# A change to a kernel

A Trainium2 kernel in raw Bass. Each change is traced through the code before it is run; then its result is given, and at the end why.

## The inputs

From the reference program:

~~~python
D_MODEL = 1024
BATCH = 1
SEQ = 1024
DEPTH = 1
DEC_BATCH = 8
DEC_SEQ = 8
PAST_LEN = 8192
PAGE_SIZE = 128
GDN_HEADS = 4
GDN_DK = 128
GDN_DV = 128
CONV_W = 4
GDN_CHUNK = 64
MLA_HEADS = 4
Q_LORA = 256
KV_LORA = 256
QK_NOPE = 128
QK_ROPE = 64
V_DIM = 128
ROPE_THETA = 10000.0
QBLK = 128
N_EXPERTS = 64
TOP_K = 8
N_GROUPS = 8
TOPK_GROUPS = 4
D_EXPERT = 256
D_SHARED = 256
ROUTED_SCALE = 2.5
EXPERT_BLOCK = 128
PLE_DIM = 256
EPS = 1e-6
GDN_QK_W = GDN_HEADS * GDN_DK
GDN_V_W = GDN_HEADS * GDN_DV
CONV_CH = 2 * GDN_QK_W + GDN_V_W
MLA_V_W = MLA_HEADS * V_DIM
MIX_WIDTH = GDN_V_W + MLA_V_W
MLA_Q_W = MLA_HEADS * (QK_NOPE + QK_ROPE)
MLA_SCALE = (QK_NOPE + QK_ROPE) ** -0.5
IN_SIZES = (CONV_CH, GDN_V_W, GDN_HEADS, GDN_HEADS, Q_LORA, KV_LORA, QK_ROPE)
IN_SPLITS = [int(s) for s in np.cumsum(IN_SIZES)[:-1]]
IN_WIDTH = int(sum(IN_SIZES))
kernel_name = 'hybrid_gdn_mla_moe_ple_step'
~~~

The reference program's inputs, by name, type and shape:

~~~text
x_prompt: float32 [1, 1024, 1024]
x_sample: float32 [8, 8, 1024]
p_prompt: float32 [1, 1, 1024, 256]
p_sample: float32 [1, 8, 8, 256]
cache_ckv: float32 [1, 640, 128, 256]
cache_krope: float32 [1, 640, 128, 64]
state_gdn: float32 [1, 8, 4, 128, 128]
state_conv: float32 [1, 8, 3, 1536]
page_table: int32 [8, 64]
g_mix: float32 [1, 1024]
w_in: float32 [1, 1024, 2632]
gdn_conv_w: float32 [1, 4, 1536]
gdn_a_log: float32 [1, 4]
gdn_dt_bias: float32 [1, 4]
gdn_norm: float32 [1, 128]
mla_g_q: float32 [1, 256]
mla_w_uq: float32 [1, 256, 768]
mla_g_kv: float32 [1, 256]
mla_w_uk: float32 [1, 256, 4, 128]
mla_w_uv: float32 [1, 256, 4, 128]
w_out: float32 [1, 1024, 1024]
g_ffn: float32 [1, 1024]
w_router: float32 [1, 1024, 64]
router_bias: float32 [1, 64]
w_exp_gate: float32 [1, 64, 1024, 256]
w_exp_up: float32 [1, 64, 1024, 256]
w_exp_down: float32 [1, 64, 256, 1024]
w_sh_gate: float32 [1, 1024, 256]
w_sh_up: float32 [1, 1024, 256]
w_sh_down: float32 [1, 256, 1024]
g_ple: float32 [1, 1024]
w_ple_gate: float32 [1, 1024, 1024]
w_ple_proj: float32 [1, 256, 1024]
g_final: float32 [1024]
~~~

## The kernel

This version passes the check below. Parts that the changes do not touch are left out, as marked.

~~~python
from collections import namedtuple
from contextlib import ExitStack
import numpy as np
import concourse.bass as bass
from concourse import mybir
F32 = mybir.dt.float32
I32 = mybir.dt.int32
ALU = mybir.AluOpType
ACT = mybir.ActivationFunctionType
AX_X = mybir.AxisListType.X
P = 128
D = 1024
KD = D // P
TP = 8
# ... lines 15 to 17 left out
H = 4
# ... lines 19 to 21 left out
RO = 64
ZW, LW, TW = H * DK, 2 * R, RO + 2 * H
# ... lines 24 to 27 left out
MLA_SCALE = float(DK + RO) ** -0.5
# ... lines 29 to 76 left out
def tiles(eng, n, body, first=0):
# ... lines 78 to 83 left out
def part(area, at, *shape):
    n = int(np.prod(shape))
    ap = area[:, at:at + n]
    if len(shape) == 2:
        return ap.rearrange("p (a b) -> p a b", a=shape[0])
    if len(shape) == 4:
        return ap.rearrange("p (a b c e) -> p a b c e", a=shape[0], b=shape[1], c=shape[2])
    if len(shape) == 3:
        return ap.rearrange("p (a b c) -> p a b c", a=shape[0], b=shape[1])
    return ap
def early_parts(early):
    W, half = DK + RO, RO // 2
    return {
# ... lines 97 to 102 left out
        "lt": part(early, 4288, 2, LW + RO),
# ... lines 104 to 113 left out
    at = area[:, CHUNK * (1 - u):CHUNK * (2 - u)]
# ... lines 115 to 117 left out
    def part(at, *shape):
        ap = area[:, at:at + int(np.prod(shape))]
        if len(shape) == 2:
            return ap.rearrange("p (a n) -> p a n", a=shape[0])
        if len(shape) == 3:
            return ap.rearrange("p (a b n) -> p a b n", a=shape[0], b=shape[1])
        return ap
# ... lines 125 to 128 left out
def phase_gdn(nc, d):
# ... lines 130 to 138 left out
    with ExitStack() as st, Semaphores(nc) as s:
# ... lines 140 to 142 left out
        LR = LW + RO
# ... lines 144 to 194 left out
        S = c.sb("p2_S", W4)
# ... lines 196 to 315 left out
        with nc.Block() as block:
            @block.sync
            def _(sp):
# ... lines 319 to 328 left out
                def load_ahead():
# ... lines 330 to 334 left out
                    for i, t in enumerate((TP, 0)):
                        sp.dma_start(at["lt"][:, i], d["nat"][t, :, ZW:ZW + LW + RO]).then_inc(ahead_in, 16)
# ... lines 337 to 345 left out
                    for n, page in enumerate(ids):
# ... lines 347 to 393 left out
            def _(pe):
# ... lines 395 to 406 left out
                def nat(p, n, first, last):
# ... lines 408 to 417 left out
                    for k in range(first, last):
                        i = pe.matmul(bank[:, 0:w], uT[:, k], wn[:, k, at:at + w], start=(k == 0), stop=(k == KD - 1),
                                      skip_group_check=True)
# ... lines 421 to 436 left out
                def raw(t):
# ... lines 438 to 443 left out
                    for a, bank in enumerate((psQ, psK, psR)):
# ... lines 445 to 538 left out
                def sample_core(t):
                    def by_batch(n, bank, lhs, rhs, cols_of, done):
                        for h in range(H):
                            pe.matmul(bank[:, h], lhs(h), rhs(h), start=True, stop=False, skip_group_check=True)
                            for k in range(SB):
                                cols = slice(ST * k, ST * k + ST)
                                i = pe.matmul(bank[:, h, cols], Ss[:, k, h], cols_of(h)[:, cols],
                                              start=False, stop=(k == SB - 1), skip_group_check=True)
# ... lines 547 to 616 left out
            def _(act):
# ... lines 618 to 624 left out
                def turned_u(p):
                    if p:
                        act.wait_ge(nat_done, 3 * p)
                    for a, bank in enumerate((psA, psB)):
                        act.wait_ge(u_turned, 2 * p + a + 1)
                        act.copy(uT[:, 4 * a:4 * a + 4].rearrange("p k n -> p (k n)"), bank[:]).then_inc(uT_ready, 1)
                def z_out(p):
# ... lines 632 to 634 left out
                    act.copy(zb[:, p % 2, 0:ZW], psB[:, 0:ZW]).then_inc(nat_out, 1)
                def rest_out(p):
                    act.wait_ge(nat_done, 3 * p + 2)
                    act.wait_ge(nat_stored, 16 * p)
                    act.copy(lat[:, LW:LR], psA[:, 0:RO])
                    act.copy(zb[:, p % 2, ZW:ZW + 2 * H], psA[:, RO:RO + 2 * H]).then_inc(nat_out, 1)
                def latents_out(p):
                    act.wait_ge(nat_done, 3 * p + 3)
                    act.copy(lat[:, 0:LW], psB[:]).then_inc(nat_out, 1)
# ... lines 644 to 655 left out
                def squares(t):
# ... lines 657 to 660 left out
                    for a, (bank, squared) in enumerate(((psQ, qn), (psK, kn))):
# ... lines 662 to 673 left out
                def turned(t):
                    act.wait_ge(pe_turned_kb, t + 1)
                    act.copy(kbT[:], psR[:]).then_inc(act_kbT, 1)
                def level(t, l):
# ... lines 678 to 681 left out
                    act.copy(all_heads(Wm[:, l % 2], l, 0), psW[:].rearrange("p h n -> p (h n)")[:, 0:H * HALF]
                             .rearrange("p (b n) -> p b n", n=1 << l)).then_inc(act_W, 1)
                    if l >= 2:
                        act.wait_ge(pe_TT, turned_TT(t, l - 1))
                        act.copy(all_heads(X[:, 1], l - 1, 1), all_heads(psV, l - 1, 1)).then_inc(act_TT, 1)
# ... lines 687 to 689 left out
                def v_new(t):
                    act.wait_ge(pe_v_new, t + 1)
                    act.copy(vn[:], psV[:]).then_inc(act_vn, 1)
                def out(t):
# ... lines 694 to 696 left out
                    act.copy(o[:], (psK if t == TP else psV)[:]).then_inc(act_o, 1)
# ... lines 698 to 703 left out
                def out_turned(t):
# ... lines 705 to 707 left out
                    act.copy(oT[:], psR[:]).then_inc(act_oT, 1)
# ... lines 709 to 1009 left out
                    if t is not None:
                        zero(t, 1)
                        zero(t, 2)
                        blocks(t, 1)
                        blocks(t, 2)
                        for l in range(3, LV):
                            blocks(t, l)
                            zero(t, l)
                            if l == 3 and f is not None:
                                gated(f)
                    elif f is not None:
                        gated(f)
                    if f is not None:
                        scaled_k(f)
                        rest(f)
                        pool.wait_ge(dve_LT, f + 1)
                        blocks(f, 0)
                pool.wait_ge(qkv_done, 3 * NT)
                pool.drain()
                for b in range(SB):
                    pool.tensor_scalar(kdb[:, b], kd[:, TP % 2], rows_b[:, b:b + 1], None, ALU.mult).then_inc(s_state_kd, 1)
def phase_latents(nc, d, m):
    phase_attention(nc, d)
def phase_attention(nc, d):
    G, J, PC = 2, JJ, PCC
    NC = NPAGE // PC
    NQ = SLOTS // P
    FAR = 1e30
    HT = H * ST
    KW = KWW
    UN = NC + 1
    NU = G * UN
    N = TP * H
    W = DK + RO
    half = RO // 2
    n_pool = d["cache"].shape[0]
    PAGES = {"sync": range(0, 10), "scalar": range(10, 12), "gpsimd": range(12, 16)}
    DIRECT = len(PAGES["sync"]) + len(PAGES["scalar"])
    ENGINE = {"sync": mybir.EngineType.SP, "scalar": mybir.EngineType.Activation}
    per_tile = (2, 2, 2, 3, 3, 3, 3, 3)
    slot_units = []
    for n in per_tile:
        first = sum(per_tile[:len(slot_units) // H])
        slot_units += [first, None, first + 1, first + 2 if n == 3 else None]
    slot_units += [sum(per_tile)]
    lead = slot_units[-1] + 1
    mix_units = [(lead + 2 * t, lead + 2 * t + 1) if lead + 2 * t < NU + 2 else (None, None) for t in range(NT)]
    def chunk(k):
        if k is None:
            return None
        g, i = k // UN, k % UN
        return g * NC + i if 0 <= k < NU and i < NC else None
    def unit(c):
        return c // NC * UN + c % NC
    ident, order, perm, early, pages = (d["sb_" + n] for n in ("ident", "order", "perm", "early", "pages"))
    area = d["sb_area"]
    extra = d["extra"] = nc.dram_tensor("scratch_extra", (P, 4), I32).ap()
    with d["lent"], ExitStack() as st, Semaphores(nc) as s:
        c = Ctx(nc, st)
        prompt = c.sb("at_prompt", [P, 16896])
        small = c.sb("at_small", [P, 784])
        at = early_parts(early)
        w_uq, w_uk, w_ukT, gq, gkv, cs, lt, sq, cq, \
            ckv, kr, tk, qr, tq, cT = (at[n] for n in (
                "w_uq", "w_uk", "w_ukT", "gq", "gkv", "cs", "lt", "sq", "cq",
                "ckv", "kr", "tk", "qr", "tq", "cT"))
        w_out = part(early, 0, KD, D)
        sg = part(early, 8192, DE)
# ... lines 1078 to 1086 stand in the diff
        om = part(prompt, 15360, 2, H, P)
        s_qn = part(prompt, 11264, H, SR)
        e_base = part(prompt, 11520, 2, E)
        pages_all = part(prompt, 11648, G * NC, J * PC).bitcast(I32)
        none = part(prompt, 13312, NQ, E, 2).bitcast(I32)
        pad = part(prompt, 16640, NQ, 2).bitcast(I32)
        oT = part(prompt, 0, 2, KD, P)
        x = part(prompt, 2048, 2, D)
        g_bc = part(prompt, 4096, D)
        hh = part(prompt, 5120, 2, D)
        w_sh = part(prompt, 7168, KD, 2 * DE)
        w_dn = part(prompt, 11264, 2, D)
        n2 = part(prompt, 13312, 2, D)
        nT = part(prompt, 15360, KD, P)
        w_r = part(prompt, 16384, KD, E)
        zeros = part(prompt, 1024, D)
        late = prompt[:, 3072:4096]
        nb = part(late, 0, E)
        cum = part(late, 64, 2, E)
        past = part(late, 192, E)
        turn_pos = part(late, 256, E)
        eidx = part(late, 320, P)
        key = part(late, 448, E)
        cap = part(late, 512, 2, E)
        posd = part(late, 640, E)[0:E]
        iota = part(late, 704, E // len(TAILS))
        at_n = part(late, 712, 1)
        at_e = part(late, 713, 1)
        done_b = part(late, 714, 1)
        own = part(late, 715, 1)
        pos = part(late, 716, 1)
        first_e = part(late, 717, 1)
        causal = c.sb("at_causal", [P, P])
        w_uv = c.sb("at_w_uv", [P, 2, H * DK])
        mask = c.sb("at_mask", [P, G, SR])
        rows = c.sb("at_rows", [P, G * NC * PC], I32)
        token = c.sb("at_token", [P, NT], I32)
        s_cT = c.sb("at_s_cT", [P, 4, P])
        s_kr = c.sb("at_s_kr", [RO, SR])
        s_V = c.sb("at_s_V", [P, R])
        qg = c.sb("at_qg", [P, G, 2, J, HT])
        qz = c.sb("at_qz", [P, G, 2, J, HT])
        kt, vt = zip(*(cache_parts(area, u) for u in range(2)))
        s_pb = c.sb("at_s_pb", [P, 2, PC * PAGE])
        s_pts = c.sb("at_s_pts", [P, 2, PC, P])
        acc = c.sb("at_acc", [P, R])
        ols = c.sb("at_ols", [P, 2, P])
        s_om = c.sb("at_s_om", [P, H, P])
        bias = c.sb("at_bias", [P, E])
        before = c.sb("at_before", [P, P])
        ones = c.sb("at_ones", [P, P])
        junk = c.sb("at_junk", [P, 8, E])
        entry = c.sb("at_entry", [P, 2, TOPK, 2], I32)
        d8 = c.sb("at_d8", [P, 2, 8], I32)
        lst = c.sb("at_lst", [P, 4], I32)
        rn = part(small, 0, 2, 2)
        mx = part(small, 4, 2)
        rs = part(small, 6, 2)
        eps = part(small, 8, 1)
        mc = part(small, 9, 1)
        den = part(small, 10, 1)
        ss = part(small, 11, 1)
        ws = part(small, 12, 1)
        top = part(small, 16, NU + G)
        nm = part(small, 56, NU)
        corr = part(small, 92, NU)
        sums = part(small, 128, NU)
        gs = part(small, 164, NG)
# ... lines 1155 to 1170 left out
        psS = c.ps("at_psS", [P, TP * P])
# ... lines 1172 to 1205 left out
        c_qrT = s.sem("at_c_qrT")
# ... lines 1207 to 1216 left out
        scored = s.sem("at_scored")
# ... lines 1218 to 1304 left out
        with nc.Block() as block:
            @block.sync
            def _(sp):
                tile = lambda i: TP if i == 0 else i - 1
                def load_tile(i):
# ... lines 1310 to 1315 left out
                    sp.dma_start(lt[:, i % 2], d["nat"][tile(i), :, ZW:ZW + LW + RO]).then_inc(tile_in[i % 2], 16)
# ... lines 1317 to 1356 left out
                for k in range(LAST):
# ... lines 1358 to 1372 left out
                    if k == N - H:
                        sp.wait_ge(p_qrT, TP)
                        sp.wait_ge(c_qrT, TP)
# ... lines 1376 to 1474 left out
            def _(pe):
                def turn_w():
                    for a in range(2):
                        for h in range(H):
                            i = pe.transpose(psS[:, (a * H + h) * P:(a * H + h + 1) * P], w_uk[:, h, a * P:(a + 1) * P], ident[:])
# ... lines 1480 to 1489 left out
                        for k in range(2):
                            i = pe.matmul(bank[:, h, 0:w], w_uq[:, k, h * W:h * W + DK], cT_[:, k, 0:w],
                                          start=(k == 0), stop=(k == 1))
                    i.then_inc(sem, 1)
                def ropes(bank, cT_, i, sem):
                    w_rope = w_uq[:].rearrange("p k (h n) -> p k h n", h=H)[:, :, :, DK:W]
                    for k in range(2):
                        pe.matmul(bank[:, 0:2].rearrange("p a n -> p (a n)").rearrange("p (h n) -> p h n", h=H),
                                  cT_[:, k], w_rope[:, k], start=(k == 0), stop=(k == 1))
                    pe.transpose(bank[0:RO, 2], kr[:, i % 2].rearrange("p a n -> p (a n)"), ident[:]).then_inc(sem, 1)
                def turn_qr(bank, i, sem):
                    for h in range(H):
                        j = pe.transpose(bank[0:RO, h], qr[:, i % 2, h].rearrange("p a n -> p (a n)"), ident[:])
                    j.then_inc(sem, 1)
                def s_latents():
                    turn_latents(psL, 0, sp_turned)
                def s_nope():
                    pe.wait_ge(sc_turned, 1)
                    nope(psL, s_cT, SR, sp_qn)
                def s_ropes():
                    pe.wait_ge(sc_qn, 1)
                    ropes(psL, s_cT, 0, sp_qr)
                def s_absorb():
                    pe.wait_ge(sc_qr, 1)
                    for a in range(2):
                        for h in range(H):
                            i = pe.matmul(psL[:, 2 * a + h // 2, SR * (h % 2):SR * (h % 2) + SR], w_uk[:, h, a * P:(a + 1) * P],
                                          s_qn[:, h], start=True, stop=True)
                    i.then_inc(sp_lat, 1)
                def s_turn_qr():
                    pe.wait_ge(sc_lat, 1)
                    turn_qr(psL, 0, sp_qrT)
                def bank_of(t):
                    return psL if t else psO
                def piece0(t):
                    if t == 1:
                        pe.wait_ge(sc_qrT, 1)
                    if t >= 2:
                        pe.wait_ge(c_qrT, t)
                    turn_latents(bank_of(t), t + 1, p_turned)
                def piece1(t):
                    pe.wait_ge(c_turned, t + 1)
                    nope(bank_of(t), cT, P, p_qn)
                def piece2(t):
                    pe.wait_ge(c_qn, t + 1)
                    ropes(bank_of(t), cT, t + 1, p_qr)
                def piece3(t):
                    pe.wait_ge(c_qr, t + 1)
                    for h in range(H):
                        for a in range(2):
                            i = pe.matmul(bank_of(t)[:, h], w_ukT[:, a, h], cT[:, 2 + a], start=(a == 0), stop=(a == 1))
                    i.then_inc(p_kn, 1)
                def piece4(t):
                    pe.wait_ge(c_kn, t + 1)
                    if t == 0:
                        pe.wait_ge(w_uv_in, 16)
                    for a in range(2):
                        i = pe.matmul(bank_of(t)[:].rearrange("p h n -> p (h n)"), cT[:, 2 + a], w_uv[:, a],
                                      start=(a == 0), stop=(a == 1))
                    i.then_inc(p_v, 1)
                def piece5(t):
                    pe.wait_ge(c_v, t + 1)
                    turn_qr(bank_of(t), t + 1, p_qrT)
                def scores(n):
                    t, h = n // H, n % H
                    if h == 0:
                        pe.wait_ge(c_qrT, t + 1)
                    if t < 4 and n >= 2:
                        pe.wait_ge(p_ready, n - 1)
                    if t >= 4:
                        pe.wait_ge(p_ready, n)
                    at = 512 * (n % 2) if t < 4 else 0
# ... lines 1562 to 1569 stand in the diff
                    if n >= 1:
                        pe.wait_ge(pt_low, n)
                        if high(n - 1):
                            pe.wait_ge(pt_high, high(n - 1))
                    for b in range(n // H + 1):
                        i = pe.transpose(psT[:, b], pb[:, n % 2, b * P:(b + 1) * P], ident[:])
                    i.then_inc(turned, 1)
                def weigh(n):
                    t, h = n // H, n % H
                    pe.wait_ge(pt_low, n + 1)
                    if high(n):
                        pe.wait_ge(pt_high, high(n))
                    if n >= 1:
                        pe.wait_ge(o_out, n)
                    for b in range(t + 1):
                        i = pe.matmul(psO[:, 0], V[:, b, h * DK:(h + 1) * DK], pts[:, n % 2, b], start=(b == 0), stop=(b == t))
                    i.then_inc(o_done, 1)
                def s_score(k):
                    g, c_ = k // UN, chunk(k)
                    if k == 0:
                        pe.wait_ge(sc_qrT, 1)
                        pe.wait_ge(s_zeroed, 1)
                    if k:
                        pe.wait_ge(s_p_ready, k)
                    if c_ is None:
                        for j in range(J):
                            out = ssS[HT * j:HT * (j + 1), 0:SR]
                            pe.matmul(out, qg[:, g, 0, j], s_cT[:, 2, 0:SR], start=True, stop=False, skip_group_check=True)
                            pe.matmul(out, qg[:, g, 1, j], s_cT[:, 3, 0:SR], start=False, stop=False, skip_group_check=True)
                            i = pe.matmul(out, qz[0:RO, g, 0, j], s_kr[:], start=False, stop=True, skip_group_check=True)
                    else:
                        u = c_ % 2
                        if c_ > 0:
                            pe.wait_ge(k_in[u], 16 * DIRECT * (c_ // 2 + u))
                            pe.wait_ge(k_gathered[u], 16 * (J * PC - DIRECT) * (c_ // 2 + u))
                        for a in range(2):
                            for j in range(J):
                                out = ssS[HT * j:HT * (j + 1)].rearrange("p (q w) -> p q w", q=PC)
                                pe.matmul(out, qg[:, g, a, j], kt[u][:, j, :, a * P:(a + 1) * P],
                                          start=(a == 0), stop=False, skip_group_check=True)
                        for a in range(2):
                            for j in range(J):
                                out = ssS[HT * j:HT * (j + 1)].rearrange("p (q w) -> p q w", q=PC)
                                i = pe.matmul(out[:, :, a * PAGE // 2:(a + 1) * PAGE // 2], qz[:, g, a, j], kt[u][:, j, :, R:KW],
                                              start=False, stop=True, skip_group_check=True)
                    i.then_inc(s_scored, 1)
                def s_turn(k):
                    pe.wait_ge(s_p_ready, k + 1)
                    if k:
                        pe.wait_ge(s_added, k)
                    if k == UN:
                        pe.wait_ge(so_out, 1)
                    if chunk(k) is None:
                        i = pe.transpose(ssV[0:SR, 0], s_pb[:, k % 2, 0:SR], ident[:])
                    else:
                        for q in range(PC):
                            i = pe.transpose(ssV[:, q], s_pb[:, k % 2, q * P:(q + 1) * P], ident[:])
                    i.then_inc(s_turned, 1)
                def s_weigh(k):
                    c_ = chunk(k)
                    out = ssV[:, 0:2].rearrange("p a n -> p (a n)")
                    pe.wait_ge(s_pt_ready, k + 1)
                    if c_ is None:
                        for j in range(J):
                            i = pe.matmul(out[HT * j:HT * (j + 1)], s_pts[0:SR, k % 2, 0, HT * j:HT * (j + 1)], s_V[0:SR],
                                          start=True, stop=True, skip_group_check=True)
                    else:
                        if c_ > 0:
                            pe.wait_ge(v_in[c_ % 2], 16 * DIRECT * (c_ // 2 + c_ % 2))
                            pe.wait_ge(v_gathered[c_ % 2], 16 * (J * PC - DIRECT) * (c_ // 2 + c_ % 2))
                        for q in range(PC):
                            for j in range(J):
                                i = pe.matmul(out[HT * j:HT * (j + 1)], s_pts[:, k % 2, q, HT * j:HT * (j + 1)],
                                              vt[c_ % 2][:, j, q], start=(q == 0), stop=(q == PC - 1), skip_group_check=True)
# ... lines 1644 to 1714 left out
                def mix(t):
# ... lines 1716 to 1726 left out
                    for a in range(2):
                        for k in range(KD):
                            w = s_om[:, k - H] if t == TP and k >= H else oT[:, u, k]
                            i = pe.matmul(psS[:, 512 * a:512 * a + 512], w, w_out[:, k, 512 * a:512 * a + 512],
# ... lines 1731 to 1742 left out
                def route(t):
                    pe.wait_ge(nT_ready, t + 1)
                    if t == 0:
                        pe.wait_ge(m_w_in, 16 * 3)
                        pe.wait_ge(c_qrT, TP)
# ... lines 1748 to 1752 left out
                def shared_in(t, first=0, last=KD):
# ... lines 1754 to 1758 left out
                    for k in range(first, last):
                        i = pe.matmul(psG, nT[:, k], w_sh[:, k], start=(k == 0), stop=(k == KD - 1), skip_group_check=True)
# ... lines 1761 to 1767 left out
                def shared_out(t):
                    pe.wait_ge(hT_ready, t + 1)
                    pe.wait_ge(h_ready, min(t + 2, NT))
                    for a in range(2):
                        for k in range(2):
                            i = pe.matmul(psS[:, 512 * a:512 * a + 512], hT[:, k], w_dn[:, k, 512 * a:512 * a + 512],
                                          start=(k == 0), stop=(k == 1))
                    i.then_inc(shared_done, 1)
                def rank(t):
                    n = P if t < TP else SR
                    if t == 0:
                        pe.wait_ge(ones_ready, 1)
                        pe.wait_ge(w_in, 16 * 5)
                    pe.wait_ge(sel_ready, t + 1)
                    bank = rank_bank(t)
                    pe.matmul(bank[0:n, E:2 * E], before[0:n, 0:n], sel[0:n], start=True, stop=True)
                    pe.matmul(bank[:, 2 * E:3 * E], ones[0:n], sel[0:n], start=True, stop=True).then_inc(ranked, 1)
                mix(0)
                for t in range(TP - 1):
                    va, vb = mix_units[t]
                    unit_scores(va)
                    mix(t + 1)
                    unit_turns(va)
                    turn_n(t)
                    unit_weighs(va)
                    route(t)
                    shared_in(t)
                    unit_scores(vb)
                    turn_hs(t)
                    unit_turns(vb)
                    shared_out(t)
                    unit_weighs(vb)
                    rank(t)
                mix(TP)
                turn_n(TP - 1)
                route(TP - 1)
                shared_in(TP - 1)
                turn_hs(TP - 1)
                turn_n(TP)
                rank(TP - 1)
                shared_out(TP - 1)
                route(TP)
                shared_in(TP, 0, 5)
                rank(TP)
                shared_in(TP, 5, KD)
                pe.wait_ge(perm_ready, 1)
                pe.matmul(psR[:, 0:E], ones[0:E], posd[:], start=True, stop=True)
                pe.matmul(psR[:, E:2 * E], eidx[0:E], perm[:], start=True, stop=True).then_inc(order_done, 1)
                turn_hs(TP)
                shared_out(TP)
            @block.scalar
            def _(act):
                def root(i):
                    u = i % 2
                    if i >= 2:
                        act.wait_ge(tile_in[u], 48 * (i // 2))
                        act.wait_ge(normed, i - 1)
                    for a in range(2):
                        act.activation(sq[:, u, a], lt[:, u, R * a:R * a + R], ACT.Square, accum_out=rn[:, u, a:a + 1])
                    act.drain()
                    act.activation(rn[:, u], rn[:, u], ACT.Sqrt, bias=eps[:], scale=1.0 / R).then_inc(rooted, 1)
                def bank_of(t):
                    return psL if t else psO
                def copy0(t):
                    act.wait_ge(p_turned, t + 1)
                    act.copy(cT[:], bank_of(t)[:]).then_inc(c_turned, 1)
                def copy1(t):
                    act.wait_ge(p_qn, t + 1)
                    act.copy(QN[:, t % 2], bank_of(t)[:]).then_inc(c_qn, 1)
                def copy3(t):
                    act.wait_ge(p_kn, t + 1)
                    act.copy(KN[:, :, t * P:(t + 1) * P], bank_of(t)[:]).then_inc(c_kn, 1)
                def copy4(t):
                    act.wait_ge(p_v, t + 1)
# ... lines 1842 to 1848 stand in the diff
                def s_copy1():
                    act.wait_ge(sp_qn, 1)
                    act.copy(s_qn[:], psL[:, :, 0:SR]).then_inc(sc_qn, 1)
                def s_copy5():
                    act.wait_ge(sp_qrT, 1)
                    act.wait_ge(s_zeroed, 1)
                    for g in range(G):
                        for a in range(2):
                            src = psL[0:RO, :, J * ST * g:J * ST * (g + 1)].rearrange("p h (j t) -> p j h t", j=J)
                            i = act.copy(qz[RO * a:RO * (a + 1), g, a].rearrange("p j (h t) -> p j h t", h=H), src)
                    i.then_inc(sc_qrT, 1)
                def exp(n):
                    t, u = n // H, n % 2
                    act.wait_ge(max_ready, n + 1)
                    if n >= 2:
                        act.wait_ge(turned, n - 1)
                    if n == 0:
                        act.wait_ge(none_stored, 16)
                    at = 512 * u if t < 4 else 0
                    act.activation(pb[:, u, 0:(t + 1) * P], psS[:, at:at + (t + 1) * P], ACT.Exp, bias=mx[:, u:u + 1],
                                   scale=MLA_SCALE, accum_out=rs[:, u:u + 1]).then_inc(p_ready, 1)
                def high_blocks(n):
                    t = n // H
                    if t < 4:
                        return
                    act.wait_ge(turned, n + 1)
                    act.wait_ge(o_done, n - 1)
                    act.copy(pts[:, n % 2, 4:t + 1], psT[:, 4:t + 1]).then_inc(pt_high, 1)
                def out(n):
                    t, h = n // H, n % H
                    act.wait_ge(o_done, n + 1)
                    if t >= 2 and h == 0:
                        act.wait_ge(o_stored[t % 2], 16 * (t // 2))
                    act.copy(om[:, t % 2, h], psO[:, 0]).then_inc(o_out, 1)
                def s_exp(k):
                    g, i = k // UN, k % UN
                    w = PC * PAGE if i < NC else SR
                    act.wait_ge(s_max, k + 1)
                    if k >= 2:
                        act.wait_ge(s_turned, k - 1)
                    act.activation(corr[:, k:k + 1], top[:, k + g:k + g + 1], ACT.Exp, bias=nm[:, k:k + 1], scale=MLA_SCALE)
                    act.activation(s_pb[:, k % 2, 0:w], ssS[:, 0:w], ACT.Exp, bias=nm[:, k:k + 1], scale=MLA_SCALE,
                                   accum_out=sums[:, k:k + 1]).then_inc(s_p_ready, 1)
                def more_k(v):
                    ahead = chunk(v)
                    if ahead is not None and ahead + 2 < G * NC:
                        ids[ahead + 2] = page_ids("scalar", ahead + 2)
                        act.wait_ge(s_scored, v + 1)
                        load_k(act, "scalar", ahead + 2, ids[ahead + 2])
                def more_v(v):
                    back = chunk(at_unit(v, 1))
                    if back is not None and back + 2 < G * NC:
                        act.wait_ge(s_pv_done, v)
                        load_v(act, "scalar", back + 2, ids.pop(back + 2))
                act.wait_ge(eps_ready, 1)
                root(0)
                root(1)
                ids = {1: page_ids("scalar", 1)}
                load_k(act, "scalar", 1, ids[1])
                act.wait_ge(wk_turned, 1)
                act.copy(w_ukT[:, 0], psS[:, 0:H * P].rearrange("p (h n) -> p h n", h=H)).then_inc(wk_low, 1)
                s_copy0()
                load_v(act, "scalar", 1, ids[1])
                copy0(0)
                s_copy1()
                copy1(0)
                root(2)
                copy3(0)
# ... lines 1917 to 1951 left out
                    act.activation(ss[:], ss[:], ACT.Sqrt, bias=eps[:], scale=1.0 / D).then_inc(m_rooted, 1)
                def unit_exp(v):
                    if at_unit(v, 0) is not None:
                        s_exp(v)
                front(0)
                for t in range(NT):
                    va, vb = mix_units[t]
                    unit_exp(va)
                    more_k(va)
                    act.wait_ge(n_turned, t + 1)
                    if t == 0:
                        act.wait_ge(o_stored[1], 16 * TP // 2)
                    act.copy(nT[:, 0:4], psT[:, 0:4])
                    act.copy(nT[:, 4:8], psT[:, 4:8]).then_inc(nT_ready, 1)
                    more_v(va)
                    act.wait_ge(routed, t + 1)
                    act.activation(scores_r[:], psR[:, 0:E], ACT.Sigmoid).then_inc(scores_ready, 1)
                    if t + 1 < NT:
                        front(t + 1)
                    act.wait_ge(gated, t + 1)
                    act.activation(sg[:], psG[:, 0:DE], ACT.Silu).then_inc(silu_ready, 1)
                    unit_exp(vb)
                    more_k(vb)
                    act.wait_ge(hs_turned, t + 1)
                    act.copy(hT[:], hs_bank(t)[:, 0:2]).then_inc(hT_ready, 1)
                    more_v(vb)
            @block.vector
            def _(dve):
                def rope(out, tmp, x, i, wide):
                    cos, sin = cs[:, i % 3, 0:1], cs[:, i % 3, 1:2]
                    dve.drain()
                    dve.tensor_tensor(out, x, wide(cos, 2), ALU.mult)
                    dve.tensor_tensor(tmp[0], x[..., 1:2, :], wide(sin, 1), ALU.mult)
                    dve.tensor_tensor(tmp[1], x[..., 0:1, :], wide(sin, 1), ALU.mult)
                    dve.drain()
                    dve.tensor_tensor(out[..., 0:1, :], out[..., 0:1, :], tmp[0], ALU.subtract)
                    return dve.tensor_tensor(out[..., 1:2, :], out[..., 1:2, :], tmp[1], ALU.add)
                def norm(i):
                    u = i % 2
                    dve.wait_ge(rooted, i + 1)
                    dve.reciprocal(rn[:, u], rn[:, u])
                    dve.drain()
                    if i == 2:
                        dve.wait_ge(sp_qr, 1)
                    if i >= 3:
                        dve.wait_ge(p_qr, i - 2)
                    if i >= 2:
                        dve.wait_ge(lat_stored[u], 32 * (i // 2))
                    dve.scalar_tensor_tensor(cq[:, u], lt[:, u, 0:R], rn[:, u, 0:1], gq[:], ALU.mult, ALU.mult)
                    dve.scalar_tensor_tensor(ckv[:, u], lt[:, u, R:2 * R], rn[:, u, 1:2], gkv[:], ALU.mult, ALU.mult)
                    rope(kr[:, u], (tk[:, 0:1], tk[:, 1:2]), lt[:, u, LW:LW + RO].rearrange("p (a n) -> p a n", a=2), i,
                         lambda a, k: bc(a, [P, k, half])).then_inc(normed, 1)
                def rope_q(bank, i):
                    x = bank[:, 0:2].rearrange("p a n -> p (a n)").rearrange("p (h a n) -> p h a n", h=H, a=2)
                    return rope(qr[:, i % 2], (tq[:, :, 0:1], tq[:, :, 1:2]), x, i,
                                lambda a, k: bc(a.unsqueeze(1), [P, H, k, half]))
                def s_copy2():
                    dve.wait_ge(sp_qr, 1)
                    dve.tensor_copy(s_kr[:], psL[0:RO, 2, 0:SR])
                    rope_q(psL, 0).then_inc(sc_qr, 1)
                def s_copy3():
                    dve.wait_ge(sp_lat, 1)
                    for g in range(G):
                        for a in range(2):
                            src = psL[:, 2 * a:2 * a + 2].rearrange("p b (h n) -> p (b h) n", h=2)
                            src = src[:, :, J * ST * g:J * ST * (g + 1)].rearrange("p h (j t) -> p j h t", j=J)
                            i = dve.tensor_copy(qg[:, g, a].rearrange("p j (h t) -> p j h t", h=H), src)
                    i.then_inc(sc_lat, 1)
# ... lines 2020 to 2026 stand in the diff
                    dve.wait_ge(p_ready, n + 1)
                    dve.reciprocal(rs[:, u:u + 1], rs[:, u:u + 1])
                    dve.drain()
                    dve.tensor_scalar(pb[:, u, 0:w], pb[:, u, 0:w], rs[:, u:u + 1], None, ALU.mult).then_inc(divided, 1)
                def row_max(n):
                    t, u = n // H, n % 2
                    at = 512 * u if t < 4 else 0
                    dve.wait_ge(scored, n + 1)
                    last = psS[:, at + t * P:at + (t + 1) * P]
                    dve.tensor_tensor(last, last, causal[:], ALU.add)
                    dve.drain()
                    dve.tensor_reduce(mx[:, u:u + 1], psS[:, at:at + (t + 1) * P], AX_X, ALU.max)
                    dve.drain()
                    dve.tensor_scalar(mx[:, u:u + 1], mx[:, u:u + 1], -MLA_SCALE, None, ALU.mult).then_inc(max_ready, 1)
                def low(n):
                    w = min(4, n // H + 1)
                    dve.wait_ge(turned, n + 1)
                    if n >= 2:
                        dve.wait_ge(o_done, n - 1)
                    dve.tensor_copy(pts[:, n % 2, 0:w], psT[:, 0:w]).then_inc(pt_low, 1)
                def s_row_max(k):
                    g, i = k // UN, k % UN
                    w = PC * PAGE if i < NC else SR
                    dve.wait_ge(s_scored, k + 1)
                    if i == NC:
                        dve.tensor_tensor(ssS[:, 0:SR], ssS[:, 0:SR], mask[:, g], ALU.add)
                        dve.drain()
                    dve.tensor_reduce(mc[:], ssS[:, 0:w], AX_X, ALU.max)
                    dve.drain()
                    dve.tensor_tensor(top[:, k + g + 1:k + g + 2], top[:, k + g:k + g + 1], mc[:], ALU.max)
                    dve.drain()
                    dve.tensor_scalar(nm[:, k:k + 1], top[:, k + g + 1:k + g + 2], -MLA_SCALE, None, ALU.mult).then_inc(s_max, 1)
                def s_low(k):
                    dve.wait_ge(s_turned, k + 1)
                    if k >= 2:
                        dve.wait_ge(s_pv_done, k - 1)
                    if chunk(k) is None:
                        dve.tensor_copy(s_pts[0:SR, k % 2, 0], ssV[0:SR, 0]).then_inc(s_pt_ready, 1)
                    else:
                        dve.tensor_copy(s_pts[:, k % 2], ssV[:]).then_inc(s_pt_ready, 1)
                def s_add(k):
                    dve.wait_ge(s_pv_done, k + 1)
                    dve.scalar_tensor_tensor(den[:], den[:], corr[:, k:k + 1], sums[:, k:k + 1], ALU.mult, ALU.add)
                    dve.scalar_tensor_tensor(acc[:], acc[:], corr[:, k:k + 1], ssV[:, 0:2].rearrange("p a n -> p (a n)"),
                                             ALU.mult, ALU.add).then_inc(s_added, 1)
                def s_scale():
                    dve.drain()
                    dve.reciprocal(mc[:], den[:])
                    dve.drain()
                    dve.tensor_scalar(acc[:], acc[:], mc[:], None, ALU.mult).then_inc(acc_ready, 1)
                def s_ols(g):
                    dve.wait_ge(acc_turned, g + 1)
                    dve.tensor_copy(ols[:], ssV[:, 0:2]).then_inc(ols_ready, 1)
                def s_om_out(g):
                    dve.wait_ge(so_done, g + 1)
                    dve.tensor_copy(s_om[:, :, J * ST * g:J * ST * (g + 1)],
                                    ssV[:, 2].rearrange("p (h n) -> p h n", h=H)).then_inc(so_out, 1)
                dve.memset(eps[:], EPS).then_inc(eps_ready, 1)
                norm(0)
                dve.drain()
                dve.tensor_copy(s_V[:], ckv[:, 0])
                norm(1)
                dve.memset(qz[:], 0.0)
                dve.memset(s_om[:], 0.0)
                dve.memset(acc[:], 0.0)
                dve.memset(den[:], 0.0)
                for g in range(G):
                    dve.memset(top[:, g * (UN + 1):g * (UN + 1) + 1], NEG)
# ... lines 2095 to 2101 left out
                dve.tensor_copy(w_ukT[:, 1], psS[:, H * P:2 * H * P].rearrange("p (h n) -> p h n", h=H)).then_inc(wk_high, 1)
# ... lines 2103 to 2144 left out
                def residual(t):
# ... lines 2146 to 2149 left out
                    dve.tensor_tensor(hh[:, u], x[:, u], psS[:], ALU.add).then_inc(h_ready, 1)
# ... lines 2151 to 2198 left out
                def shared(t):
                    dve.wait_ge(shared_done, t + 1)
                    dve.tensor_tensor(hh[:, t % 2], hh[:, t % 2], psS[:], ALU.add).then_inc(m_acc_ready, 1)
# ... lines 2202 to 2227 left out
                def turn_places():
# ... lines 2229 to 2233 left out
                    for more in sorted(set(MORE_ROWS), reverse=True):
                        at = [j for j, b in enumerate(MORE_ROWS) if b == more]
                        for n, j in enumerate(at):
# ... lines 2237 to 2346 left out
def phase_experts(nc, d):
# ... lines 2348 to 2357 left out
    with ExitStack() as st, Semaphores(nc) as s:
# ... lines 2359 to 2370 left out
        rows_a = c.sb("p8_rows_a", [P, E + 1], I32)
# ... lines 2372 to 2378 left out
        part = c.sb("p8_part", [P, len(MORE_ROWS)])
# ... lines 2380 to 2495 left out
        def down_a(pe, u):
            for half in range(2):
                cols = slice(512 * half, 512 * half + 512)
# ... lines 2499 to 2502 left out
        def down_b(pe, u, b):
            w = D * b // P
            for k in range(HC):
                for q in range(P // b):
                    i = pe.matmul(pY[b * q:b * q + b, 1, 0:w], hT[:, k, P:P + b], wd[:, u, k, w * q:w * q + w],
                                  start=(k == 0), stop=(k == HC - 1), skip_group_check=True)
            return i
        with nc.Block() as block:
# ... lines 2511 to 2579 left out
            def _(pe):
# ... lines 2581 to 2618 left out
                def project(n, bank):
                    for a in range(2):
                        cols = slice(512 * a, 512 * a + 512)
# ... lines 2622 to 2669 left out
            def _(act):
                def xa(t):
                    act.wait_ge(turned_a, t.e + 1)
                    act.copy(xT[:, t.u, 4:8, 0:P], pT[:, 4:8]).then_inc(xa_act, 1)
# ... lines 2674 to 2691 left out
                for a in range(2):
                    act.wait_ge(p_turned, a + 1)
                    act.copy(ple["pT"][:, 4 * a:4 * a + 4].rearrange("p t k n -> p (t k n)"), pY[:, a]).then_inc(pT_ready, 1)
                act.wait_ge(p_turned, 3)
                act.copy(ple["pT"][:, NT - 1], pT[:, 0:2]).then_inc(pT_ready, 1)
                for n in range(FIRST):
                    act.wait_ge(p_projected, n + 1)
                    act.copy(ple["early"][:, n], pY[:, n % 2]).then_inc(p_kept, 1)
# ... lines 2700 to 2703 left out
            def _(dve):
# ... lines 2705 to 2710 left out
                def rows_of(t):
                    i = dve.tensor_copy(rows[:, t.u, 0:1], rows_a[:, bass.ds(t.e, 1)])
# ... lines 2713 to 2715 left out
                def step(t):
                    n = P + t.more
                    if t.is_static and t.e == E - 4:
                        dve.wait_ge(over_in, 16)
                        dve.tensor_copy(rows_a[:, E:E + 1], idx_over[:, 0:1])
# ... lines 2721 to 2744 left out
                    i = dve.tensor_copy(rows_y[:, t.u, 0:1], rows_a[:, bass.ds(t.e, 1)])
# ... lines 2746 to 2773 left out
                dve.tensor_copy(rows_a[:, 0:E], pTp[:, 0:E])
# ... lines 2775 to 2864 left out
def phase_combine(nc, d, m):
# ... lines 2866 to 2869 left out
    with d["kept"], ExitStack() as st, Semaphores(nc) as s:
# ... lines 2871 to 2897 left out
        def half(a):
            return slice(512 * a, 512 * a + 512)
        with nc.Block() as block:
# ... lines 2901 to 2944 left out
            def _(act):
# ... lines 2946 to 2955 left out
                def turn(t):
                    act.wait_ge(turned, t + 1)
                    act.copy(nT[:, t % 2, 0:4], psT[:, 0:4])
                    act.copy(nT[:, t % 2, 4:8], psT[:, 4:8]).then_inc(nT_ready, 1)
# ... lines 2960 to 3021 left out
def constants():
# ... lines 3023 to 3030 left out
    half = RO // 2
# ... lines 3032 to 3070 left out
def layout(v):
    w = v['w_in'][0]
    at = np.cumsum([0, 3 * ZW, ZW, H, H, R, R, RO])
    qkv, z, b, a, cq, ckv, kr = (w[:, at[n]:at[n + 1]] for n in range(7))
    ck = v['cache_ckv'][0]
    ins = {
# ... lines 3077 to 3097 left out
        "cacheT": np.concatenate([ck.reshape(-1, PAGE, 2, P).transpose(0, 3, 2, 1).reshape(-1, P, R),
                                  v['cache_krope'][0].reshape(-1, 2, PAGE // 2, RO).transpose(0, 1, 3, 2).reshape(-1, P, PAGE // 2)], 2),
# ... lines 3100 to 3102 left out
def outputs():
    return {"y": (NT, P, D), "ckv": (NT, P, R), "krope": (NT, P, RO), "gdn_p": (P, H, P), "gdn_s": (P, SB, H, P),
# ... lines 3105 to 3147 left out
~~~

## The check

Each version is built for the chip and then run in the instruction-level simulator with its race detector on. The run must end, and the outputs must be finite and agree with the reference within bounds. A version can fail by a data race, a semaphore race, a deadlock, NaN or inf, wrong values, a read of memory that it has not written, or a refusal by the build. The simulator fills memory that was never written with NaN and refuses most reads of bytes that still belong to an earlier tile.

## Change 1, to the kernel above

~~~diff
--- before.py
+++ after.py
@@ -1078,9 +1078,9 @@
         hs = part(early, 8448, DE)
         hT = part(early, 8704, 2, P)
         KN = part(prompt, 0, H, TP * P)
-        KR = part(prompt, 4096, TP * P)[0:RO]
+        KR = part(prompt, 4096, TP * P // 2)
         QN = part(prompt, 5120, 2, H, P)
-        QR = part(prompt, 6144, 2, H, P)[0:RO]
+        QR = part(prompt, 6144, 2, H, P)
         V = part(prompt, 7168, TP, H * DK)
         pts = part(prompt, 11264, 2, TP, P)
         pb = part(prompt, 13312, 2, TP * P)
@@ -1562,8 +1562,12 @@
                     for k in range(0, (t + 1) * P, 512):
                         w = min(512, (t + 1) * P - k)
                         out = psS[:, at + k:at + k + w]
-                        pe.matmul(out, QN[:, t % 2, h], KN[:, h, k:k + w], start=True, stop=False)
-                        i = pe.matmul(out, QR[:, t % 2, h], KR[:, k:k + w], start=False, stop=True)
+                        pe.matmul(out, QN[:, t % 2, h], KN[:, h, k:k + w], start=True, stop=False, skip_group_check=True)
+                        for a in range(2):
+                            rows_a = slice(RO * a, RO * (a + 1))
+                            i = pe.matmul(out.rearrange("p (b a n) -> p b a n", a=2, n=P // 2)[:, :, a], QR[rows_a, t % 2, h],
+                                          KR[rows_a, k // 2:(k + w) // 2].rearrange("p (b n) -> p b n", n=P // 2),
+                                          start=False, stop=True, skip_group_check=True)
                     i.then_inc(scored, 1)
                 def turn(n):
                     pe.wait_ge(divided, n + 1)
@@ -1842,7 +1846,8 @@
                     act.copy(V[:, t], bank_of(t)[:].rearrange("p h n -> p (h n)")).then_inc(c_v, 1)
                 def copy5(t):
                     act.wait_ge(p_qrT, t + 1)
-                    act.copy(QR[:, t % 2], bank_of(t)[0:RO]).then_inc(c_qrT, 1)
+                    act.copy(QR[0:RO, t % 2], bank_of(t)[0:RO])
+                    act.copy(QR[RO:P, t % 2], bank_of(t)[0:RO]).then_inc(c_qrT, 1)
                 def s_copy0():
                     act.wait_ge(sp_turned, 1)
                     act.copy(s_cT[:], psL[:]).then_inc(sc_turned, 1)
@@ -2020,7 +2025,9 @@
                 def copy2(t):
                     bank = psL if t else psO
                     dve.wait_ge(p_qr, t + 1)
-                    dve.tensor_copy(KR[:, t * P:(t + 1) * P], bank[0:RO, 2])
+                    for a in range(2):
+                        dve.tensor_copy(KR[RO * a:RO * (a + 1), t * P // 2:(t + 1) * P // 2],
+                                        bank[0:RO, 2, a * P // 2:(a + 1) * P // 2])
                     rope_q(bank, t + 1).then_inc(c_qr, 1)
                 def divide(n):
                     u, w = n % 2, (n // H + 1) * P
~~~

### Trace

1. The diff, hunk by hunk.
- Views: `KR` becomes 128 partitions by 512 words at 4096 (was 64 by 1024). `QR` becomes 128 partitions of [2, H, 128] at 6144 (was 64 partitions).
- `scores`: the nope matmul gains `skip_group_check=True`. The rope matmul becomes two, `a` = 0, 1, each with K = 64, on partitions 0-63 and 64-127, writing alternate 64-column blocks of `psS`.
- `copy5`: ScalarE writes `QR[0:RO]` and `QR[RO:P]` from the same PSUM source. The increment of `c_qrT` is on the second.
- `copy2`: VectorE writes two 64-column halves of a tile's rope keys to the two partition halves of `KR`.

2. Space. `KR` ends at 4096 + 512 = 4608, short of `QN` at 5120. `QR` is 2*4*128 = 1024 words, 6144 to 7168, where `V` begins. Both lie in `prompt`, which is already 128 partitions wide, so nothing grows. `g_bc` at 4096 and `hh` at 5120 overlay these views, but they already spanned 128 partitions. Their loading waits are in lines left out. The final reader of `KR` and `QR` is still the matmul group that ends with `scored`, so the reuse point does not move.

3. Does the key layout match? `copy2(t)` puts keys 0-63 of tile t at partitions 0-63, columns 64t to 64t+64, and keys 64-127 at partitions 64-127, same columns.
- t = 0: columns 0:64. t = 3: 192:256. t = 7: 448:512, the end of `KR`.
- `scores` at t = 0: k = 0, w = 128, `out` splits as b = 1, a = 2, n = 64, and `KR[rows_a, 0:64]` has b = 1. Shapes agree.
- t = 3: w = 512, b = 4, `KR[rows_a, 0:256]`. Block b, half a lands in score columns 128b + 64a, which is key 128b + 64a. Right.
- t = 7: second trip k = 512, w = 512, `KR[rows_a, 256:512]`. Right. At t = 4 the second trip has w = 128 and reads 256:320, one block. Right.

4. Is every byte of the upper halves written before its read? `QR[RO:P, t % 2]` comes from `copy5(t)`, and `scores` waits `c_qrT >= t + 1` at h = 0. The first copy has no increment, but ScalarE is strict FIFO and the second copy carries the completion. Tile t's KR is written before `rope_q(...).then_inc(c_qr, 1)`, with drains inside `rope`. `piece3` waits `c_qr >= t + 1`, and later pieces lead to `c_qrT`. Both halves are covered.

5. Are the shifted copies legal? The source is `bank[0:RO]`, 64 partitions from 0; the destination starts at 64. `s_copy5` in the unchanged text writes `qz[RO * a:...]` from `psL[0:RO]` in that form on ScalarE. On VectorE there is a single tensor input, so the quadrant rule for two SBUF inputs is not touched. The start partition 64 is a quadrant boundary. Elements are fp32 and aligned.

6. Does WAR on `QR` still hold? Slot t % 2 is rewritten by `copy5(t)` after `p_qrT`, raised by a transpose after earlier PE work. MATMULs complete in program order, so any score matmul issued before that transpose has finished. This depends on the piece/score interleaving as before, and both new matmuls sit inside the old one's position.

7. Accumulation flags. The nope matmul with `start=True` clears the bank's bits over its quadrants and sets them for its w columns. Each rope matmul has `start=False` and names half of those columns, where the bit is set, so it adds. The two halves together touch each column once. `stop` has no hardware effect according to the Trainium skill's page on PSUM, and group checking is skipped. Arithmetic is correct.

8. Where in the array do the two rope matmuls run? Their operands:
- a = 0: `QR[0:64, t % 2, h]` and `KR[0:64, ...]`, K = 64, starting at partition 0: row tile 0.
- a = 1: `QR[64:128, ...]` and `KR[64:128, ...]`, K = 64, starting at partition 64: row tile 64.
The row tile follows from the start partition. Both have 128 output columns of the array, so both write all four quadrants.

9. Which bank do they write? For n = 0, `at` = 0, `out` = `psS[:, 0:128]`; a = 0 writes columns 0-63 and a = 1 writes 64-127, one 2 KiB bank. For t = 3 each writes 256 columns of one bank, interleaved. For t = 7, k = 0 and k = 512 each have the pair in one bank. Disjoint columns do not separate them.

10. Does anything order the pair? Between `i = pe.matmul(...)` at a = 0 and at a = 1 there is no wait and no full-array matmul. The Trainium skill's page on the tensor engine states that matmuls in distinct row groups run concurrently, started about 4 ns apart, although they start and end in program order. The page on PSUM states that different row tiles may not access one bank at the same time, that software must keep them apart, and that two such writes in one bank and quadrant raise `PSUM_COLLISION` (at 4 or more fp32 columns). Here each has at least 64 columns. Queue order therefore does not close this.

11. Was the old form exposed? It had K = 128 for nope, then K = 64 at partition 0: one row tile of the 64-row mode, and the full-array matmul shares rows with it. The sample path avoids the pair too: `qz[:, g, a, j]` passes all 128 partitions, with zeros from `dve.memset(qz[:], 0.0)` in the unused half. The new code instead slices the rows. The printed row slices with h, `s_kr` and `qz[0:RO]` all begin at partition 0. So the new pair is the first printed case of unlike row tiles in one bank.

12. Weighing. Layout, coverage, flags and waits come out right, so wrong values, unwritten reads and deadlock have no support. What is left is the unordered pair of writes from row tiles 0 and 64 into one `psS` bank, present from the first `scores(0)` on every schedule. The forecast is a PSUM bank conflict, with the remaining doubt whether the simulator models row tiles as concurrent writers.

Verdict before the run: it fails with a data race (chance of passing: 23 in 100).

### Result

The version failed with a data race.

~~~text
PsumBankConflict: PSUM bank conflict (core 0): PE WRITE(at_psS) and the earlier PE WRITE(at_psS) both use PSUM bank 0, partitions 0-31, and nothing orders them: the earlier instruction is PE instruction #2520 and engine PE is only synchronized with PE instructions through #2502. PSUM collision: two Tensor Engine matmuls from different row tiles (stationary operands at SBUF partitions 0 and 64, tiling mode 64x128) write the same PSUM bank quadrant (partitions 0-127 and 0-127) without ordering. The PE array runs different row tiles of one tiling mode concurrently; on trn2 this is NRT error 1004 (PSUM_COLLISION) at 4 or more fp32 columns per matmul and silently wrong sums at 1-2 columns.
Prior Instruction I-11241 :  PE Matmult out=[dt.float32@at_psS_set:[[1024, 128], [1, 64]]] in=[dt.float32@at_prompt_set+4096:[[16896, 64], [1, 64]], dt.float32@at_prompt_set+6144:[[16896, 64], [1, 128]]] start_tensor_calc=False stop_tensor_calc=True tile_size=(64, 128) tile_position=(0, 0) 
Current Instruction I-11242 :  PE Matmult out=[dt.float32@at_psS_set+64:[[1024, 128], [1, 64]]] in=[dt.float32@at_prompt_set+1085440:[[16896, 64], [1, 64]], dt.float32@at_prompt_set+1087488:[[16896, 64], [1, 128]]] start_tensor_calc=False stop_tensor_calc=True tile_size=(64, 128) tile_position=(64, 0)  update:S[at_scored]++1
~~~

## Trying a fix

Step 10 found it. I-11241 is the `a` = 0 rope matmul at tile position (0, 0), I-11242 the `a` = 1 one at (64, 0). Both write bank 0 of `at_psS`, and PE is synchronized only through #2502, before #2520. A completion wait between them is needed.

~~~diff
--- before.py
+++ after.py
@@ -1205,4 +1205,5 @@
         c_v = s.sem("at_c_v")
         c_qrT = s.sem("at_c_qrT")
+        rope_low = s.sem("at_rope_low")
         sp_turned = s.sem("at_sp_turned")
         sp_qn = s.sem("at_sp_qn")
@@ -1560,13 +1561,20 @@
                         pe.wait_ge(p_ready, n)
                     at = 512 * (n % 2) if t < 4 else 0
+                    spans = []
                     for k in range(0, (t + 1) * P, 512):
                         w = min(512, (t + 1) * P - k)
                         out = psS[:, at + k:at + k + w]
+                        spans.append((k, w, out))
                         pe.matmul(out, QN[:, t % 2, h], KN[:, h, k:k + w], start=True, stop=False, skip_group_check=True)
-                        for a in range(2):
-                            rows_a = slice(RO * a, RO * (a + 1))
+                    for a in range(2):
+                        rows_a = slice(RO * a, RO * (a + 1))
+                        if a == 1:
+                            pe.wait_ge(rope_low, n + 1)
+                        for k, w, out in spans:
                             i = pe.matmul(out.rearrange("p (b a n) -> p b a n", a=2, n=P // 2)[:, :, a], QR[rows_a, t % 2, h],
                                           KR[rows_a, k // 2:(k + w) // 2].rearrange("p (b n) -> p b n", n=P // 2),
                                           start=False, stop=True, skip_group_check=True)
+                        if a == 0:
+                            i.then_inc(rope_low, 1)
                     i.then_inc(scored, 1)
                 def turn(n):
~~~

The last `a` = 0 matmul raises `rope_low` on completion, after every earlier matmul, and PE waits for n + 1 before changing row tile. Its single increment per `scores(n)` is issued before the wait, so it cannot deadlock. Reuse of a bank by a later `scores` is already ordered by `p_ready`. The doubts are the cost of one more semaphore in a phase with many, and a fault the conflict hid in the left-out lines. Chance of passing: 87 in 100.

The patched version passed the check.

The pass confirms that the completion wait on `rope_low` orders the two row tiles, and no second fault showed; the patched version was not run on a chip. The wait value n + 1 also rests on `scores` being called once for each n in rising order; those calls are in lines left out. It cures the fault and keeps the packed `KR` and the doubled `QR`. It gives up any overlap of the two tiles. From t = 4 on, one wait stands for both banks, a little more order than each bank's pair needs.

## Why change 1 failed

The deciding rule is in the message and in the Trainium skill's PSUM page: matmuls from different row tiles of one tiling mode may not write one bank and quadrant at once, and queue order does not keep them apart. Before the change, `QR` and `KR` lay on partitions 0 to 63, so the rope matmuls stayed in one row tile. A chip would be harmed: the skill measured error 1004 at 4 or more columns.

The trace in hindsight. The forecast was right, by the real cause. Steps 8 to 10 decided it, and they hold. Step 12 left open whether the simulator models row tiles as concurrent writers; the message settles that it does. Step 2 left the overlay waits for `g_bc` and `hh` to lines left out, and step 6 took the interleaving of pieces and scores to be as before. The failing run tested neither; the patched version passed with both unchanged, so the check found no fault there.

To carry over. When a change makes matmuls read operands that start at different partitions, so that they run in different row tiles of one tiling mode, check that they do not write the same PSUM bank and quadrant, or that the later one waits for the earlier one's completion; disjoint columns of one bank are not enough.
